# A change to a kernel

A Trainium2 kernel in Tile. Each change is traced through the code before it is run; then its result is given, and at the end why.

## The inputs

From the reference program:

~~~python
D_MODEL = 1024
BATCH = 1
SEQ = 512
DEPTH = 1
N_HEADS = 8
HEAD_DIM = 64
V_DIM = 2 * HEAD_DIM
QK_WIDTH = N_HEADS * 2 * HEAD_DIM
ATTN_WIDTH = N_HEADS * V_DIM
LRU_WIDTH = D_MODEL
LRU_BLOCKS = 8
LRU_BLOCK = LRU_WIDTH // LRU_BLOCKS
CONV_WIDTH = 4
LRU_C = 8.0
D_FF = 4 * D_MODEL
N_BUCKETS = 32
MAX_DISTANCE = 128
Q_BLOCK = 128
EPS = 1e-6
IN_WIDTH = 3 * QK_WIDTH // 2 * 0 + QK_WIDTH + QK_WIDTH + ATTN_WIDTH + 2 * LRU_WIDTH + 2 * D_MODEL
kernel_name = 'hybrid_diffattn_rglru_gated_block'
_drawn_inputs = setup_inputs
def setup_inputs(seed: int = 0) -> dict:
    key = jax.random.key(seed)
    ks = jax.random.split(key, 24)
    f32 = jnp.float32
    nrm = lambda k, shape, scale: jax.random.normal(k, shape, f32) * scale
    gain = lambda k, shape: 1.0 + 0.05 * jax.random.normal(k, shape, f32)
    x = jax.random.normal(ks[0], (BATCH, SEQ, D_MODEL), f32)
    u = jax.random.uniform(ks[15], (DEPTH, LRU_WIDTH), f32, minval=0.9, maxval=0.999)
    a0 = u ** (1.0 / LRU_C)
    lru_lambda = jnp.log(a0) - jnp.log1p(-a0)
    return {
        'x': x,
        'norm_mix_g': gain(ks[1], (DEPTH, D_MODEL)),
        'w_in': nrm(ks[2], (DEPTH, D_MODEL, IN_WIDTH), D_MODEL ** -0.5),
        'q_norm_g': gain(ks[3], (DEPTH, HEAD_DIM)),
        'k_norm_g': gain(ks[4], (DEPTH, HEAD_DIM)),
        'lambda_q1': nrm(ks[5], (DEPTH, HEAD_DIM), 0.1),
        'lambda_k1': nrm(ks[6], (DEPTH, HEAD_DIM), 0.1),
        'lambda_q2': nrm(ks[7], (DEPTH, HEAD_DIM), 0.1),
        'lambda_k2': nrm(ks[8], (DEPTH, HEAD_DIM), 0.1),
        'subln_g': gain(ks[9], (DEPTH, V_DIM)),
        'conv_w': nrm(ks[10], (DEPTH, CONV_WIDTH, LRU_WIDTH), CONV_WIDTH ** -0.5),
        'conv_b': nrm(ks[11], (DEPTH, LRU_WIDTH), 0.02),
        'w_rg_a': nrm(ks[12], (DEPTH, LRU_BLOCKS, LRU_BLOCK, LRU_BLOCK), LRU_BLOCK ** -0.5),
        'b_rg_a': nrm(ks[13], (DEPTH, LRU_BLOCKS, LRU_BLOCK), 0.02),
        'w_rg_x': nrm(ks[14], (DEPTH, LRU_BLOCKS, LRU_BLOCK, LRU_BLOCK), LRU_BLOCK ** -0.5),
        'b_rg_x': nrm(ks[16], (DEPTH, LRU_BLOCKS, LRU_BLOCK), 0.02),
        'lru_lambda': lru_lambda,
        'w_proj_attn': nrm(ks[17], (DEPTH, ATTN_WIDTH, D_MODEL), ATTN_WIDTH ** -0.5),
        'w_proj_rnn': nrm(ks[18], (DEPTH, LRU_WIDTH, D_MODEL), LRU_WIDTH ** -0.5),
        'w_out': nrm(ks[19], (DEPTH, D_MODEL, D_MODEL), D_MODEL ** -0.5),
        'norm_mlp_g': gain(ks[20], (DEPTH, D_MODEL)),
        'w_up': nrm(ks[21], (DEPTH, D_MODEL, D_FF), D_MODEL ** -0.5),
        'w_down': nrm(ks[22], (DEPTH, D_FF, D_MODEL), D_FF ** -0.5),
        'rel_bias': nrm(ks[23], (N_BUCKETS, N_HEADS), 0.5),
    }
def setup_inputs(seed=0):
    import zlib
    import numpy as np
    out = dict(_drawn_inputs(seed))
    spreads = {}
    factors = {'k_norm_g': 2.701, 'lambda_q1': 64.0, 'lambda_k2': 3.396, 'b_rg_a': 64.0, 'b_rg_x': 39.255}
    for name, (base, spread) in spreads.items():
        noise = np.random.default_rng([zlib.crc32(name.encode()), seed]).standard_normal(out[name].shape)
        drawn = base * np.exp(spread * noise) if base else spread * noise
        out[name] = __import__('jax').numpy.asarray(drawn.astype(out[name].dtype))
    for name, factor in factors.items():
        out[name] = (out[name] * factor).astype(out[name].dtype)
    return out
~~~

## The kernel

This version passes the check below. Parts that the changes do not touch are left out, as marked.

~~~python
import math
from contextlib import ExitStack
import numpy as np
import concourse.bass as bass
import concourse.tile as tile
from concourse import mybir
from concourse.masks import make_identity
from concourse._compat import with_exitstack
F32 = mybir.dt.float32
F32R = mybir.dt.float32r
I32 = mybir.dt.int32
AF = mybir.ActivationFunctionType
ALU = mybir.AluOpType
AX = mybir.AxisListType
ORDER = mybir.DependencyInfo(mybir.DependencyClass.NoSync, mybir.DependencyReason.DATA)
P = 128
S = 512
DM = 1024
NT = S // P
KT = DM // P
NH = 8
DFF = 4096
EPS = 1e-6
LAMBDA_INIT = 0.8 - 0.6 * math.exp(0.0)
NBUCKET = 32
TW = 640
MASKED = -1e30
C_CW, C_CB, C_BA, C_BX, C_LM, C_QG, C_KG, C_SG, C_G1, C_G2 = 0, 32, 40, 48, 56, 64, 65, 66, 67, 75
NSM = 83
@with_exitstack
def tile_block(ctx: ExitStack, tc: tile.TileContext, x, w_in, w_rga, w_rgx, w_pa, w_pr, w_o,
               w_up, w_dn, rel_bias, smalls, lamv, onehot, out):
    nc = tc.nc
    cp = ctx.enter_context(tc.tile_pool(name="cp", bufs=1))
    dp = ctx.enter_context(tc.tile_pool(name="dp", bufs=1, space=bass.MemoryType.DRAM))
    wp = ctx.enter_context(tc.tile_pool(name="wp", bufs=3))
    hp = ctx.enter_context(tc.tile_pool(name="hp", bufs=1))
    sm = ctx.enter_context(tc.tile_pool(name="sm", bufs=4))
    es_ps = ExitStack()
    def psum_pool(name):
        es_ps.close()
        return es_ps.enter_context(tc.tile_pool(name=name, bufs=1, space=bass.MemoryType.PSUM, reuse_waits="tile"))
# ... lines 43 to 45 left out
    class InOrder:
        def __init__(self, engine):
            self.engine = engine
        def __getattr__(self, op):
            f = getattr(self.engine, op)
            def go(*a, **k):
                ins = f(*a, **k)
                i = ins.ins if hasattr(ins, "ins") else ins
                if self.engine in last:
                    tc.add_manual_dep(i, last[self.engine], ORDER, reason="order")
                last[self.engine] = i.name
                return ins
            return go
    V, A, G, T = InOrder(nc.vector), InOrder(nc.scalar), InOrder(nc.gpsimd), nc.tensor
    def psum(tag):
        return pp.tile([P, 512], F32, tag=tag, name=tag, bufs=nb[tag])
    slots = [4]
    class Weights:
        def __init__(self, ahead, raws):
            self.reqs, self.raw, self.units = [], [], []
            self.pos, self.done, self.ahead, self.raws = 0, 0, ahead, raws
        def cols(self, w, c0, k0=0, n=KT):
            for k0 in range(k0, k0 + n, 4):
                self.reqs.append((w[k0 * P:(k0 + 4) * P, c0:c0 + 256], 4))
            return self
        def fetch(self):
            while len(self.raw) < min(len(self.reqs), len(self.units) + self.raws):
                src, a = self.reqs[len(self.raw)]
                raw = wp.tile([P, a, 1024 // a], F32, tag="wraw", name="wraw", bufs=2)
                nc.sync.dma_start(raw, src.rearrange("(k p) c -> p k c", p=P))
                self.raw.append(raw)
        def cast(self, pool=None):
            assert pool or slots[0] > 0
            slots[0] -= 0 if pool else 1
            self.fetch()
            n = len(self.units)
            raw, a = self.raw[n], self.reqs[n][1]
            hi, lo = ((pool or wp).tile([P, a, 1024 // a], F32R, tag=t, name=t, bufs=2 if pool else 4) for t in ("whi", "wlo"))
            A.copy(hi, raw)
            V.tensor_tensor(out=lo, in0=raw, in1=hi.bitcast(F32), op=ALU.subtract)
            self.raw[n] = None
            self.units.append((hi, lo))
            self.fetch()
        def pump(self):
            if slots[0] > 0 and len(self.units) < min(len(self.reqs), self.pos + self.ahead):
                self.cast()
        def get(self):
            if len(self.units) == self.pos:
                self.cast()
            self.pos += 1
            return self.units[self.pos - 1]
        def free(self):
            slots[0] += 1
    def mm3(o, l, r, first, last):
        T.matmul(o, l[0], r[0], start=first, stop=False)
        T.matmul(o, l[0], r[1], start=False, stop=False)
        T.matmul(o, l[1], r[0], start=False, stop=last)
    def split(hi, lo, src, scale=None):
        if scale is None:
            A.copy(hi, src)
            V.tensor_tensor(out=lo, in0=src, in1=hi.bitcast(F32), op=ALU.subtract)
        else:
            A.activation(hi, src, AF.Copy, scale=scale)
            V.scalar_tensor_tensor(out=lo, in0=src, scalar=scale, in1=hi.bitcast(F32), op0=ALU.mult, op1=ALU.subtract)
    def cols_proj(ws, acts, done, by_col=False, nu=2):
        kn = 4 * nu
        going.append(1)
        if by_col:
            us, ps = [ws.get() for _ in range(nu)], []
            for c in range(2):
                cs = slice(c * P, (c + 1) * P)
                ps.append(psum("acc"))
                for k in range(kn):
                    hi, lo = us[k // 4]
                    mm3(ps[c], (hi[:, k % 4, cs], lo[:, k % 4, cs]), acts(k), k == 0, k == kn - 1)
                    if k % 4 == 3:
                        if c == 1:
                            ws.free()
                        else:
                            ws.pump()
                        if c + k == kn:
                            done(ps)
                            going.pop()
                        yield 2.6
            return
        ps = [psum("acc"), psum("acc")]
        for u in range(nu):
            hi, lo = ws.get()
            for k in range(4):
                kk = 4 * u + k
                r = acts(kk)
                for c in range(2):
                    cs = slice(c * P, (c + 1) * P)
                    mm3(ps[c], (hi[:, k, cs], lo[:, k, cs]), r, kk == 0, kk == kn - 1)
                if k == 3:
                    ws.free()
                if kk == kn - 1:
                    done(ps)
                    going.pop()
                ws.pump()
                yield 1.3
    def run(g):
        for _ in g:
            pass
    owed, going = [0.0], []
    def fill_in(filler, amount):
        owed[0] += amount
        while owed[0] > 0:
            got = next(filler, None)
            if got is None:
                owed[0] = 0.0
                break
            owed[0] -= got
    def chain(*gs):
        for g in gs:
            yield from g
    ident = cp.tile([P, P], F32, name="ident")
    make_identity(nc, ident)
    ones = cp.tile([P, 1], F32, name="ones")
    G.memset(ones, 1.0)
    warm = cp.tile([P, 1], F32, name="warm")
    A.activation(warm, ones, AF.Tanh)
    mhalf = cp.tile([P, 16], F32, name="mhalf")
    G.memset(mhalf, -0.5)
    def rstd_of(dst, ss, n, width):
        t = sm.tile([P, width], F32, tag="ms", name="ms")
        V.tensor_scalar(out=t, in0=ss, scalar1=1.0 / n, scalar2=EPS, op0=ALU.mult, op1=ALU.add)
        G.tensor_tensor(out=dst, in0=t, in1=mhalf[:, :width], op=ALU.pow)
    hT = [hp.tile([P, KT, S], F32R, tag=f"hT{j}", name=f"hT{j}") for j in range(2)]
    smt = cp.tile([P, NSM], F32, name="smt")
    def h_act(k):
        return hT[0][:, k, :], hT[1][:, k, :]
    def h_tok(k, t):
        ts = slice(t * P, (t + 1) * P)
        return hT[0][:, k, ts], hT[1][:, k, ts]
    def tok_proj(bank, ws, t):
        b = bank[:, 256 * (t % 2):256 * (t % 2) + 256]
        for k in range(KT):
            w = ws[k // 4]
            mm3(b, h_tok(k, t), (w[0][:, k % 4, :], w[1][:, k % 4, :]), k == 0, k == KT - 1)
            if t == NT - 1 and k % 4 == 3:
                wa.free()
        wa.pump()
    OQ, OK_, OV, OX, OG, OGA, OGR = (j * DM for j in range(7))
# ... lines 190 to 209 left out
    actp = es_act.enter_context(tc.tile_pool(name="actp", bufs=16, side="right", reuse_waits="tile"))
    def unit(name, dt=F32R):
        return actp.tile([P, 2, S], dt, tag="unit", name=name)
    def gate_out(dst, j, ps, rb=None):
        u = unit("gate", F32)
        for c in range(2):
            src = ps[c]
            if rb is not None:
                src = u[:, c, :]
                V.tensor_tensor(out=src, in0=ps[c], in1=rb, op=ALU.mult)
            A.activation(u[:, c, :], src, AF.Tanh, scale=0.5)
            dst[2 * j + c] = u[:, c, :]
    with tc.tile_pool(name="p1", bufs=1) as p1:
        on = p1.tile([P, P], F32, name="on")
        G.memset(on, 1.0)
        zero = p1.tile([P, 256], F32R, name="zero")
# ... lines 226 to 229 left out
        ssq = p1.tile([P, S], F32, name="ssq")
        xT = p1.tile([P, KT, S], F32, name="xT")
        hu = [p1.tile([P, KT, S], F32R, name=f"hu{z}", tag=f"hu{z}") for z in range(2)]
        raws = [[(wp if u else p1).tile([P, 4, 256], F32, name="wraw", tag="wraw", bufs=2) for u in range(2)] for z in range(2)]
# ... lines 234 to 242 left out
        ws = [[[wp.tile([P, 4, 256], F32R, tag=t, name=t, bufs=4) for t in ("whi", "wlo")] for u in range(2)] for z in range(2)]
        ps = [[psum("at"), psum("at")] for z in range(2)]
        for k0, k1 in pieces:
            u, kk = k0 // 4, slice(k0 % 4, (k1 - 1) % 4 + 1)
            for k in range(k0, k1):
                split(hu[0][:, k, :], hu[1][:, k, :], xT[:, k, :], smt[:, C_G1 + k:C_G1 + k + 1])
                if k == k0:
                    for z in range(2):
                        split(ws[z][u][0][:, kk, :], ws[z][u][1][:, kk, :], raws[z][u][:, kk, :])
            for k in range(k0, k1):
                sq = ssq if k == 0 else p1.tile([P, S], F32, tag="sq", name="sq", bufs=2)
# ... lines 254 to 256 left out
        def two(k):
            for z in range(2):
                for c in range(2):
                    w = ws[z][k // 4]
                    cs = slice(c * P, (c + 1) * P)
                    mm3(ps[z][c], (w[0][:, k % 4, cs], w[1][:, k % 4, cs]), (hu[0][:, k, :], hu[1][:, k, :]), k == 0, k == KT - 1)
        for k in range(5):
            two(k)
        slots[0] = 2
        wa.cast()
        pr = psum("at")
        for t in range(NT):
            T.matmul(pr[:, t:t + 1], ssq[:, t * P:(t + 1) * P], ones, start=True, stop=True)
        rs = sm.tile([P, NT], F32, tag="rs4", name="rs4")
        rstd_of(rs, pr[:, :NT], DM, NT)
        dg = p1.tile([P, S], F32, name="dg", tag="sq", bufs=2)
        for t in range(NT):
            A.activation(dg[:, t * P:(t + 1) * P], ident, AF.Copy, scale=rs[:, t:t + 1])
        two(5)
        wa.cast()
        rb = p1.tile([P, S], F32, name="rb")
        gu = cols_proj(wa, lambda k: (hu[0][:, k, :], hu[1][:, k, :]), lambda ps: gate_out(tga, 2, ps, rb))
        pb = psum("acc")
        T.matmul(pb, on, dg, start=True, stop=True)
# ... lines 281 to 284 left out
        for k in range(KT + 1):
            if k < KT:
                (G if k % 3 == 1 else V).tensor_tensor(out=xT[:, k, :], in0=xT[:, k, :], in1=rb, op=ALU.mult)
            if k > 0:
                split(hT[0][:, k - 1, :], hT[1][:, k - 1, :], xT[:, k - 1, :], smt[:, C_G1 + k - 1:C_G1 + k])
                next(gu)
        wa.pump()
        for z in range(2):
            gate_out(tga, z, ps[z], rb)
    qg = cp.tile([P, 1], F32, name="qg")
    V.tensor_scalar(out=qg, in0=smt[:, C_QG:C_QG + 1], scalar1=0.125, scalar2=None, op0=ALU.mult)
    kg = smt[:, C_KG:C_KG + 1]
    sg = cp.tile([P, 1], F32, name="sg")
    V.tensor_scalar(out=sg, in0=smt[:, C_SG:C_SG + 1], scalar1=1.0 - LAMBDA_INIT, scalar2=None, op0=ALU.mult)
    hb = cp.tile([P, 16], F32, name="hb")
    V.tensor_scalar(out=hb, in0=smt[:, C_BA:C_BA + 16], scalar1=0.5, scalar2=None, op0=ALU.mult)
    lneg = cp.tile([P, 1], F32, name="lneg")
    sp = cp.tile([P, 2, KT], F32, name="sp")
    tdram = dp.tile([NH, TW], F32, name="tdram")
    trep = [dp.tile([1, P * TW], F32, name=f"trep{h}", tag=f"trep{h}") for h in range(NH)]
    rdram = dp.tile([NH, S], F32, name="rdram")
    es_at = ExitStack()
    wk = es_at.enter_context(tc.tile_pool(name="wk", bufs=1, reuse_waits="tile"))
    toep = [wk.tile([P, S], F32, tag=f"toep{h}", name=f"toep{h}") for h in range(NH)]
    PT = []
    for half in range(2):
        PT.append([wk.tile([P, 2 + 2 * half, 256], F32R, name=f"pt{half}{z}", tag=f"pt{half}{z}") for z in range(2)])
        for z in range(2):
            G.memset(PT[half][z][:, 1 + 2 * half, 0:P].bitcast(F32), 0.0)
    def work(name):
        return wk.tile([P, S], F32, tag="pe", name=name, bufs=5)
    def bias_table():
        parts = ((0, 512), (512, 128))
        ohs = []
        for c0, n in parts:
            o = work("oh")
            nc.sync.dma_start(o[:64, :n], onehot[:, c0:c0 + n])
            ohs.append(o)
        rb = sm.tile([64, 32], F32, name="rbt", tag="rbt", bufs=1)
        G.memset(rb, 0.0)
# ... lines 325 to 340 left out
    def lam_diff(lt):
        lv = lt[:, :256].rearrange("p (a b c) -> p a b c", a=2, b=2)
        pv = lt[:, 256:384].rearrange("p (a c) -> p a c", a=2)
        V.tensor_tensor(out=pv, in0=lv[:, :, 0, :], in1=lv[:, :, 1, :], op=ALU.mult)
        t2 = lambda n: sm.tile([P, 2], F32, name=n, tag=n, bufs=1)
        ls, le = t2("ls"), t2("le")
        V.tensor_reduce(out=ls, in_=pv, axis=AX.X, op=ALU.add)
        A.activation(le, ls, AF.Exp)
        V.scalar_tensor_tensor(out=lneg, in0=le[:, 1:2], scalar=-LAMBDA_INIT, in1=le[:, 0:1], op0=ALU.add, op1=ALU.subtract)
    def softplus():
        lam = smt[:, C_LM:C_LM + KT]
        t8 = lambda n: sm.tile([P, KT], F32, name=n, tag=n, bufs=1)
        ab, e, den, s, s2, po, tmp, mx = (t8(n) for n in ("ab", "e", "den", "s", "s2", "po", "tmp", "mxl"))
        V.tensor_scalar(out=mx, in0=lam, scalar1=-1.0, scalar2=0.0, op0=ALU.mult, op1=ALU.max)
        V.memset(po, 1.0 / 17.0)
        A.activation(ab, lam, AF.Abs)
        A.activation(e, ab, AF.Exp, scale=-1.0)
        yield
        V.tensor_scalar(out=den, in0=e, scalar1=2.0, scalar2=None, op0=ALU.add)
# ... lines 360 to 362 left out
        V.tensor_tensor(out=s, in0=e, in1=tmp, op=ALU.mult)
        yield
        V.tensor_tensor(out=s2, in0=s, in1=s, op=ALU.mult)
        yield
        for j in range(7, -1, -1):
            V.tensor_tensor(out=tmp, in0=po, in1=s2, op=ALU.mult)
            yield
            V.tensor_scalar(out=po, in0=tmp, scalar1=1.0 / (2 * j + 1), scalar2=None, op0=ALU.add)
            yield
        V.tensor_tensor(out=tmp, in0=po, in1=s, op=ALU.mult)
        yield
        V.scalar_tensor_tensor(out=den, in0=tmp, scalar=2.0, in1=mx, op0=ALU.mult, op1=ALU.add)
        yield
        V.tensor_scalar(out=sp[:, 0, :], in0=den, scalar1=-4.0, scalar2=None, op0=ALU.mult)
        V.tensor_scalar(out=sp[:, 1, :], in0=den, scalar1=2.0, scalar2=None, op0=ALU.mult)
        yield
    def qkv_pair(j, qk, v):
        def proj(o, bank):
            ws = [wa.get(), wa.get()]
            for t in range(NT):
                if t % 2 == 0:
                    bank.append(psum("acc"))
                tok_proj(bank[t // 2], ws, t)
                yield 2.6
        def normed_a(b, qn):
            n = wk.tile([P, S], F32, tag="qn", name="qn", bufs=4)
            A.activation(n, b, AF.Square)
            ss = sm.tile([P, 8], F32, tag="ss8", name="ss8")
            V.tensor_reduce(out=ss, in_=n.rearrange("p (g d) -> p g d", g=8), axis=AX.X, op=ALU.add)
            rs = sm.tile([P, 8], F32, tag="rs8", name="rs8")
            rstd_of(rs, ss, 64, 8)
            qn.append(n)
            return b, n, rs
        def normed_b(b, n, rs):
            V.tensor_tensor(out=n.rearrange("p (g d) -> p g d", g=8), in0=b.rearrange("p (g d) -> p g d", g=8),
                            in1=rs.rearrange("p (g o) -> p g o", o=1).broadcast_to([P, 8, 64]), op=ALU.mult)
        def turn(qi, qn, gsc, hh):
            ps = psum("at")
            for t in range(NT):
                c0 = 256 * (t % 2) + P * hh
                T.transpose(out=ps[:, t * P:(t + 1) * P], in_=qn[t // 2][:, c0:c0 + P], identity=ident)
            d = unit("qkT")
            split(d[:, 0, :], d[:, 1, :], ps, gsc)
            qk[hh, qi] = d
        banks = {o: [] for o in (OQ, OK_, OV)}
        qn = {o: [] for o in (OQ, OK_)}
        pend, half = [], []
        for o, qi, gsc in ((OQ, 0, qg), (OK_, 1, kg), (OV, None, None)):
            for t, cost in enumerate(proj(o, banks[o])):
                half.append(None)
                ready = half.pop(0) if len(half) > 2 else None
                if ready:
                    normed_b(*ready)
                if t % 2 == 1:
                    b = banks[o][t // 2]
                    if o != OV:
                        half[-1] = normed_a(b, qn[o])
                    else:
                        vt = wk.tile([P, 2, 2, 256], F32R, tag="v", name="v", bufs=4)
                        split(vt[:, 0], vt[:, 1], b.rearrange("p (t c) -> p t c", t=2))
                        v.append(vt)
                if pend and t >= 2:
                    turn(*pend.pop(0))
                    cost += 0.45
                yield cost
                if j == 0 and o == OV and t == 0:
                    lam_diff(lt)
                if j == 0 and o != OQ:
                    next(bt)
            if o != OV:
                pend = [(qi, qn[o], gsc, 0), (qi, qn[o], gsc, 1)]
    def attention(fills, qks, vs, pads):
        st = {}
        def place(s):
            return s // NT, s % NT
        def logits(s):
            h, i = place(s)
            qk = qks[h // 2]
            qT, kT = qk[h % 2, 0], qk[h % 2, 1]
            N = max(256, P * (i + 1))
            lg = [psum("at"), psum("at")]
            for a, (x0, y0) in enumerate(((0, 0), (0, 1), (1, 0))):
                for c in range(2):
                    r = slice(64 * c, 64 * c + 64)
                    T.matmul(lg[c][:, :N], qT[r, x0, i * P:(i + 1) * P], kT[r, y0, :N], start=a == 0, stop=a == 2)
            st[s] = lg
        def soft_a(s):
# ... lines 450 to 452 left out
            mx = sm.tile([P, 2], F32, tag="mx", name="mx")
# ... lines 454 to 457 left out
            nm = sm.tile([P, 2], F32, tag="nm", name="nm")
            V.tensor_scalar(out=nm, in0=mx, scalar1=-1.0, scalar2=None, op0=ALU.mult)
            sums = sm.tile([P, 2], F32, tag="sums", name="sums")
            for c in range(2):
                A.activation(pe[c][:, :n], pe[c][:, :n], AF.Exp, bias=nm[:, c:c + 1], accum_out=sums[:, c:c + 1])
            st[s] = pe, sums
        def soft_b(s):
            n = P * (s % NT + 1)
            pe, sums = st[s]
            rc = sm.tile([P, 2], F32, tag="rc", name="rc")
            V.reciprocal(rc, sums)
            r2 = sm.tile([P, 1], F32, tag="r2", name="r2")
            V.tensor_scalar(out=r2, in0=rc[:, 1:2], scalar1=lneg, scalar2=None, op0=ALU.mult)
            V.tensor_scalar(out=pe[0][:, :n], in0=pe[0][:, :n], scalar1=rc[:, 0:1], scalar2=None, op0=ALU.mult)
            V.scalar_tensor_tensor(out=pe[0][:, :n], in0=pe[1][:, :n], scalar=r2, in1=pe[0][:, :n], op0=ALU.mult, op1=ALU.add)
            st[s] = pe[0]
        def turn(s):
            i = s % NT
            tp = psum("at")
            for b in range(i + 1):
                T.transpose(out=tp[:, b * P:(b + 1) * P], in_=st[s][:, b * P:(b + 1) * P], identity=ident)
            tv = tp[:, :P * (i + 1)].rearrange("p (b q) -> p b q", b=i + 1)
            half, qs = i // 2, slice((i % 2) * P, (i % 2) * P + P)
            pt = PT[half]
            split(pt[0][:, :i + 1, qs], pt[1][:, :i + 1, qs], tv)
        def av(s):
            h, i = place(s)
            half = i // 2
            pt = PT[half]
            if half == 0:
                st["av", h] = psum("at")
            o = st["av", h]
            for k in range(i + 1):
                vt = vs[h // 2][k // 2]
                hh = h % 2
                mm3(o[:, 256 * half:256 * half + 256], (vt[:, 0, k % 2, P * hh:P * hh + P], vt[:, 1, k % 2, P * hh:P * hh + P]),
                    (pt[0][:, k, :], pt[1][:, k, :]), k == 0, k == i)
        def post_a(h):
            o = st["av", h]
            of = wk.tile([P, S], F32, tag="of", name="of", bufs=2)
            sq = wk.tile([P, S], F32, tag="osq", name="osq")
            A.copy(of, o)
            A.activation(sq, o, AF.Square)
            st["of", h] = of, sq
        def post_b(h):
            of, sq = st["of", h]
            ps = psum("at")
            for t in range(NT):
                T.matmul(ps[:, t:t + 1], sq[:, t * P:(t + 1) * P], ones, start=True, stop=True)
            rs = sm.tile([P, NT], F32, tag="rs4", name="rs4")
            rstd_of(rs, ps[:, :NT], P, NT)
            G.dma_start(rdram[h, :].rearrange("(t p) -> p t", p=P), rs)
        def post_c(h):
            rb_ = wk.tile([P, S], F32, tag="osq", name="rb")
            G.dma_start(rb_, rdram[h:h + 1, :].broadcast_to([P, S]))
            st["rb", h] = rb_
        def post_d(h):
            of = st["of", h][0]
            V.tensor_tensor(out=of, in0=of, in1=st["rb", h], op=ALU.mult)
            aT[h] = unit("aT")
            split(aT[h][:, 0, :], aT[h][:, 1, :], of, sg)
        acts = {}
        def at(step, f, *a):
            acts.setdefault(step, []).append((f, a))
        for s in range(NH * NT):
            h, i = place(s)
# ... lines 524 to 535 left out
        for step in sorted(acts):
# ... lines 537 to 539 left out
            if step == 30:
                wa.ahead = wa.raws = 1
            if step == 36:
                wb.fetch()
            if step % (2 * NT) == 0 and j < NH // 2:
                run(fills[j])
                owed[0] = 0.0
            for f, a in sorted(acts[step], key=lambda z: order.index(z[0])):
                f(*a)
            next(bt, None)
            next(spg, None)
            fill_in(fills[min(j + 1, NH // 2)], pads[min(j, NH // 2)])
    def rnn_chunk(j, rp):
        def w2(name, dt=F32, bufs=2):
            return rp.tile([P, S], dt, tag=name, name=name, bufs=bufs)
        graw = rp.tile([P, 2, 2, P], F32, tag="graw", name="graw")
        for z, wsrc in enumerate((w_rga, w_rgx)):
            nc.sync.dma_start(graw[:, z], wsrc[2 * j:2 * j + 2].rearrange("n e f -> e n f"))
        gw = [rp.tile([P, 2, 2, P], F32R, tag=f"gw{z}", name=f"gw{z}") for z in range(2)]
        c1 = math.sqrt(2.0 / math.pi)
        d = [dict() for _ in range(2)]
        both = range(2)
        cw = lambda tap, c: smt[:, C_CW + 8 * tap + 2 * j + c:C_CW + 8 * tap + 2 * j + c + 1]
        def conv(px):
            def head():
                split(gw[0], gw[1], graw)
                for c in both:
                    t = 2 * j + c
                    d[c]["xc"] = w2("xc")
                    A.activation(d[c]["xc"], px[c], AF.Identity, scale=cw(3, c), bias=smt[:, C_CB + t:C_CB + t + 1])
            def tap(n):
                sh = 3 - n
                for c in both:
                    xc = d[c]["xc"]
                    V.scalar_tensor_tensor(out=xc[:, sh:], in0=px[c][:, :S - sh], scalar=cw(n, c), in1=xc[:, sh:], op0=ALU.mult, op1=ALU.add)
            def tail():
                for c in both:
                    d[c]["x2"] = w2("xh", F32R), w2("xl", F32R)
                    split(*d[c]["x2"], d[c]["xc"])
            return [head] + [lambda n=n: tap(n) for n in range(3)] + [tail]
        def gelu(pg):
            def a():
                for c in both:
                    d[c]["q"] = w2("q")
                    A.activation(d[c]["q"], pg[c], AF.Square)
                for c in both:
                    V.tensor_scalar(out=d[c]["q"], in0=d[c]["q"], scalar1=0.044715 * c1, scalar2=c1, op0=ALU.mult, op1=ALU.add)
            def b():
                for c in both:
                    V.tensor_tensor(out=d[c]["q"], in0=pg[c], in1=d[c]["q"], op=ALU.mult)
                for c in both:
                    A.activation(d[c]["q"], d[c]["q"], AF.Tanh)
            def e():
                for c in both:
                    V.scalar_tensor_tensor(out=d[c]["q"], in0=d[c]["q"], scalar=1.0, in1=pg[c], op0=ALU.add, op1=ALU.mult)
            return [a, b, e]
        def gates():
            for c in both:
                t = 2 * j + c
                th = []
                for z in range(2):
# ... lines 601 to 603 left out
                    A.activation(tt, ps, AF.Tanh, scale=0.5, bias=hb[:, 8 * z + t:8 * z + t + 1])
                    th.append(tt)
                d[c]["th"] = th
                ae = d[c]["ae"] = w2("ae")
                A.activation(ae, th[0], AF.Exp, scale=sp[:, 0, t:t + 1], bias=sp[:, 0, t:t + 1])
                A.activation(th[0], th[0], AF.Tanh, scale=sp[:, 1, t:t + 1], bias=sp[:, 1, t:t + 1])
        def lru():
            def a():
                for c in both:
                    w, ae = d[c]["th"][0], d[c]["ae"]
                    V.scalar_tensor_tensor(out=w, in0=ae, scalar=1.0, in1=w, op0=ALU.add, op1=ALU.mult)
            def b():
                for c in both:
                    w, ae = d[c]["th"][0], d[c]["ae"]
                    V.scalar_tensor_tensor(out=ae, in0=w, scalar=2.0, in1=w, op0=ALU.subtract, op1=ALU.mult)
                for c in both:
                    A.activation(d[c]["ae"], d[c]["ae"], AF.Sqrt, scale=-0.25)
            def e():
                for c in both:
                    V.scalar_tensor_tensor(out=d[c]["th"][1], in0=d[c]["th"][1], scalar=1.0, in1=d[c]["xc"], op0=ALU.add, op1=ALU.mult)
            def f():
                for c in both:
                    w = d[c]["th"][0]
                    A.activation(w, w, AF.Identity, scale=-1.0, bias=ones)
            def g():
                for c in both:
                    V.tensor_tensor(out=d[c]["th"][1], in0=d[c]["th"][1], in1=d[c]["ae"], op=ALU.mult)
            def h():
                for c in both:
                    V.tensor_tensor_scan(out=d[c]["ae"], data0=d[c]["th"][0], data1=d[c]["th"][1], initial=0.0, op0=ALU.mult, op1=ALU.add)
            def i():
                for c in both:
                    V.scalar_tensor_tensor(out=d[c]["q"], in0=d[c]["q"], scalar=0.5, in1=d[c]["ae"], op0=ALU.mult, op1=ALU.mult)
            def k():
                for c in both:
                    t = 2 * j + c
                    R[t] = rp.tile([P, 2, S], F32R, tag="R", name="R", bufs=8)
                    split(R[t][:, 0, :], R[t][:, 1, :], d[c]["q"])
            return [e, a, b, f, g, h, i, k]
        return conv, gelu, gates, lru
    def gate(dst, js):
        for j in js:
            yield from cols_proj(wa, h_act, lambda ps: gate_out(dst, j, ps), nb["at"] == 5)
    def y_attn():
        for j in range(4):
            def done(ps, j=j):
                for c in range(2):
                    d = tga[2 * j + c]
                    V.scalar_tensor_tensor(out=d, in0=d, scalar=1.0, in1=ps[c], op0=ALU.add, op1=ALU.mult)
            yield from cols_proj(wa, lambda k: (aT[k][:, 0, :], aT[k][:, 1, :]), done)
    def y_rnn(mh):
        for j in range(4):
            def done(ps, j=j):
                for c in range(2):
                    t = 2 * j + c
                    m = tgr[t]
                    V.scalar_tensor_tensor(out=m, in0=m, scalar=1.0, in1=ps[c], op0=ALU.add, op1=ALU.mult)
                    V.tensor_tensor(out=m, in0=m, in1=tga[t], op=ALU.add)
                    mT[t] = mh[0][:, t, :], mh[1][:, t, :]
                    split(mT[t][0], mT[t][1], m, 0.5)
            yield from cols_proj(wb, lambda k: (R[k][:, 0, :], R[k][:, 1, :]), done)
    ga = chain(gate(tga, [3]), gate(tgr, range(4)))
    bt = bias_table()
    next(bt)
    lt = work("lt")
    nc.sync.dma_start(lt[:, :256].rearrange("p (a b c) -> p a b c", a=2, b=2),
# ... lines 670 to 672 left out
    attention([qkv_pair(j, qks[j], vs[j]) for j in range(4)] + [ga], qks, vs, [3.6] * 4 + [2.8])
    while going:
        next(ga)
    wb.pump()
    es_at.close()
    pp = psum_pool("ppb")
    nb = {"acc": 6, "at": 2}
    with tc.tile_pool(name="rp", bufs=1, reuse_waits="tile") as rp:
# ... lines 681 to 683 left out
        def tick(cost):
            fill_in(fill, cost * 0.35)
            spare[0] += 1
            while side and spare[0] > 0:
                spare[0] -= 1
                side.pop(0)()
            spare[0] = min(spare[0], 1)
        keep = []
        pend = None
        for j in range(4):
            conv, gelu, gates, lru = rnn_chunk(j, rp)
            for n, cost in enumerate(cols_proj(wb, h_act, keep.append)):
                if pend and n == 2:
                    pend[0]()
                    side.extend(pend[1]())
                    pend = None
                tick(cost)
            side[:0] = conv(keep.pop())
            for cost in cols_proj(wb, h_act, keep.append):
                tick(cost)
            side.extend(gelu(keep.pop()))
            pend = gates, lru
        tick(2.6)
        pend[0]()
        side.extend(pend[1]())
        wa.ahead = 2
        while side:
            tick(4.0)
        run(fill)
        wb.ahead, wb.raws = 3, 2
        mh = [hp.tile([P, KT, S], F32R, tag=f"hT{j}", name=f"mT{j}") for j in range(2)]
        run(y_rnn(mh))
    es_act.close()
    pp = psum_pool("ppc")
    nb = {"acc": 8}
    fin = ctx.enter_context(tc.tile_pool(name="fin", bufs=1, reuse_waits="tile"))
    x2 = fin.tile([P, KT, S], F32, name="x2")
    for k in range(0, KT, 2):
        nc.sync.dma_start(x2[:, k:k + 2, :], x[k * P:(k + 2) * P, :].rearrange("(k p) s -> p k s", p=P))
    onesr = fin.tile([P, P], F32R, name="onesr")
    r2 = fin.tile([P, S], F32, name="r2")
    scratch = fin.tile([P, 6, S], F32, tag="us", name="scratch", bufs=2)
    G.memset(scratch[:, 0, :P], 1.0)
    V.tensor_copy(onesr, scratch[:, 0, :P])
    ssq = scratch[:, 1, :]
    def form_tile(name):
        return fin.tile([P, 4, 256], F32, tag="fa", name=name, bufs=2)
    def split_raw(fa, dst):
        split(dst[:, 0, 0:3], dst[:, 1, 0:3], fa[:, 0:3])
    def sums(fa):
        fs = fin.tile([P, 4, 256], F32, tag="fs", name="fs")
        G.tensor_tensor(out=fs[:, 0], in0=fa[:, 3], in1=fa[:, 2], op=ALU.subtract)
        G.tensor_tensor(out=fs[:, 1], in0=fs[:, 0], in1=fa[:, 0], op=ALU.subtract)
        G.tensor_tensor(out=fs[:, 2], in0=fa[:, 0], in1=fa[:, 3], op=ALU.subtract)
        G.tensor_tensor(out=fs[:, 3], in0=fa[:, 1], in1=fs[:, 1], op=ALU.add)
        return fs
    def split_sums(fs, dst):
        split(dst[:, 0, 3:7], dst[:, 1, 3:7], fs)
    h2s = [fin.tile([P, 2, 7, 256], F32R, tag=f"h2s{j}", name=f"h2s{j}") for j in range(4)]
    owing = []
    def merged(j):
        def done(ps):
            fa = form_tile("h2f")
            for c in range(2):
                t = 2 * j + c
                V.tensor_tensor(out=x2[:, t, :], in0=ps[c], in1=x2[:, t, :], op=ALU.add)
                dst = fa[:, 0:4:3, :] if c == 0 else fa[:, 1:3, :]
                A.activation(dst, x2[:, t, :].rearrange("p (h s) -> p h s", h=2), AF.Copy, scale=smt[:, C_G2 + t:C_G2 + t + 1])
            split_raw(fa, h2s[j])
            fs = sums(fa)
            owing.append(lambda: split_sums(fs, h2s[j]))
            for c in range(2):
                t = 2 * j + c
                sq = ssq if t == 0 else scratch[:, 2 + t % 2, :]
                A.activation(sq, x2[:, t, :], AF.Square)
                if t:
                    G.tensor_tensor(out=ssq, in0=ssq, in1=sq, op=ALU.add)
        return cols_proj(wb, lambda k: mT[k], done)
    PRODUCTS = {"M1": 0, "M2": 1, "M4": 2, "M5": 3, "M6": 4, "M7": 5, "M3": 6}
    TAIL = ("M6", "M5", "M7", "M3", "M4")
    units, steps = [], []
    for ch in range(4):
        for kind in ("up", "down"):
            u0 = len(units)
            for m in range(4):
                units.append((kind, ch, m))
            full, most, rest = range(4), range(3), range(3, 4)
            rows = []
            if kind == "down" or ch == 0:
                rows += [(u0, p, most) for p in ("M1", "M2", "M5")] + [(u0 + 1, p, most) for p in ("M1", "M2")]
                rows += [(u0, p, rest) for p in ("M1", "M2")] + [(u0 + 1, p, rest) for p in ("M1", "M2")]
                rows += [(u0, p, rest if p == "M5" else full) for p in TAIL] + [(u0 + 1, p, full) for p in TAIL]
            else:
                rows += [(u, p, full) for u in (u0, u0 + 1) for p in ("M1", "M2") + TAIL]
            rows += [(u, p, full) for u in (u0 + 2, u0 + 3) for p in ("M1", "M2") + TAIL]
            steps += rows
    ops = list(dict.fromkeys((u, p) for u, p, _ in steps))
    raw, tsum, cast_of, finished, banks, acts = {}, {}, {}, set(), {}, {}
    n_cast, n_load, n_add = [0], [0], [0]
    OPS = 8
    def blocks(v):
        kind, ch, m = units[v]
        w = w_up[:, 1024 * ch + 256 * m:1024 * ch + 256 * m + 256] if kind == "up" else w_dn[1024 * ch:1024 * ch + 1024, 256 * m:256 * m + 256]
        w = w.rearrange("(k two p) (h c) -> two h p k c", two=2, p=P, h=2)
        return w[0, 0], w[0, 1], w[1, 0], w[1, 1]
    def load(v):
        b11, _, b21, b22 = blocks(v)
        t = [fin.tile([P, 4, P], F32, tag="rb", name=n, bufs=6) for n in ("b11", "b21", "b22")]
        ts = wp.tile([P, 2, 4, P], F32, tag="wraw", name="t13", bufs=2)
        nc.sync.dma_start(ts[:, 0], b11)
        nc.sync.dma_start(ts[:, 1], b22)
        for d, s in zip(t, (b11, b21, b22)):
            nc.sync.dma_start(d, s)
        raw[v] = t + [ts]
    def add(v):
        b12 = blocks(v)[1]
        for z in range(2):
            G.dma_start(raw[v][3][:, z], b12, accum_op=ALU.add)
    def cast(n):
        v, p = ops[n]
        b11, b21, b22, ts = raw[v]
        if p == "M6":
            t = tsum[v] = fin.tile([P, 2, 4, P], F32, tag="t24", name="t24")
            V.tensor_tensor(out=t[:, 0], in0=ts[:, 0], in1=b22, op=ALU.add)
            V.tensor_tensor(out=t[:, 1], in0=t[:, 0], in1=b21, op=ALU.add)
        src = {"M1": b11, "M2": b21, "M3": b22, "M5": ts[:, 0], "M7": ts[:, 1]}.get(p)
        if src is None:
            src = tsum[v][:, 0 if p == "M6" else 1]
        o = wp.tile([P, 2, 4, P], F32R, tag=("whi", "wlo")[n % 2], name="op", bufs=4)
        split(o[:, 0], o[:, 1], src)
        cast_of[v, p] = o
    def pump(limit, most=2):
        while n_load[0] < len(units) and (len(wb.units) + 1 - len(wb.reqs) >= n_load[0] or len(wb.units) == len(wb.reqs)) and (
                n_load[0] < 2 or all((n_load[0] - 2, p) in cast_of for p in PRODUCTS)):
            load(n_load[0])
            n_load[0] += 1
        for _ in range(most):
            n = n_cast[0]
            if n >= len(ops) or n >= limit or (n >= OPS and ops[n - OPS] not in finished):
                return
            v, p = ops[n]
            while n_add[0] <= v or (n_add[0] == v + 1 < n_load[0] and p == "M5") or (n_add[0] < 2 == n_load[0]):
                add(n_add[0])
                n_add[0] += 1
            cast(n)
            n_cast[0] += 1
    clk, due = [0.0], []
    def later(us, f):
        due.append((clk[0] + us, f))
    def tick(us):
        clk[0] += us
        for d in sorted(due, key=lambda d: d[0]):
            if d[0] <= clk[0]:
                due.remove(d)
                d[1]()
    def up_out(v, p, X, Y, Z):
        ch, m = units[v][1:]
        if p == "M1":
            acts[v] = form_tile("uf")
        fa = acts[v]
        if p == "M1":
            A.copy(fa[:, 0], Y)
        elif p == "M2":
            V.tensor_tensor(out=fa[:, 0], in0=X, in1=fa[:, 0], op=ALU.add)
        elif p == "M6":
            A.copy(fa[:, 1], Y)
        elif p == "M5":
            A.copy(fa[:, 2], Z)
        elif p == "M7":
            V.tensor_tensor(out=fa[:, 2], in0=fa[:, 2], in1=Y, op=ALU.subtract)
        elif p == "M3":
            V.tensor_tensor(out=fa[:, 1], in0=Z, in1=fa[:, 1], op=ALU.subtract)
            A.activation(fa[:, 0:3], fa[:, 0:3], AF.Relu)
            G.tensor_tensor(out=fa[:, 0:3], in0=fa[:, 0:3], in1=fa[:, 0:3], op=ALU.mult)
        elif p == "M4":
            A.activation(fa[:, 3], Y, AF.Relu)
            G.tensor_tensor(out=fa[:, 3], in0=fa[:, 3], in1=fa[:, 3], op=ALU.mult)
            u = hp.tile([P, 2, 7, 256], F32R, tag=f"hT{m}", name=f"us{m}") if m < 2 else fin.tile([P, 2, 7, 256], F32R, tag="us", name=f"us{m}", bufs=2)
            us[m] = u
            fs = sums(fa)
            later(2.0 if m == 3 else 4.0, lambda: split_raw(fa, u))
            later(4.3 if m == 3 else 8.0, lambda: split_sums(fs, u))
    us = [None] * 4
    def down_out(v, p, X, Y, Z):
        ch, m = units[v][1:]
        for q, ps, c, h, op in (("M1", Y, 0, 0, ALU.add), ("M2", X, 0, 0, ALU.add), ("M6", Y, 1, 0, None), ("M5", Z, 1, 1, ALU.add),
                                ("M7", Y, 1, 1, None), ("M3", Z, 1, 0, ALU.add), ("M4", Y, 0, 1, ALU.add)):
            if q == p:
                o = x2[:, 2 * m + c, 256 * h:256 * h + 256]
                if op is None:
                    V.tensor_tensor(out=o, in0=o, in1=ps, op=ALU.subtract)
                else:
                    V.tensor_tensor(out=o, in0=ps, in1=o, op=op)
        if ch == 3:
            for q, c, h in (("M2", 0, 0), ("M7", 1, 1), ("M3", 1, 0), ("M4", 0, 1)):
                if q == p:
                    s = slice(256 * h, 256 * h + 256)
                    o = x2[:, 2 * m + c, s]
                    V.tensor_tensor(out=o, in0=o, in1=r2[:, s], op=ALU.mult)
                    nc.sync.dma_start(out[(2 * m + c) * P:(2 * m + c + 1) * P, s], o)
    def norm2():
        s2 = [fin.tile([P, 4, 256], F32R, tag="fa", name="s2", bufs=2) for _ in range(1)][0]
        hi, lo = s2[:, 0:2].rearrange("p a b -> p (a b)"), s2[:, 2:4].rearrange("p a b -> p (a b)")
        split(hi, lo, ssq)
        ps = psum("acc")
        T.matmul(ps, onesr, hi, start=True, stop=False)
        T.matmul(ps, onesr, lo, start=False, stop=True)
        m = scratch[:, 4, :]
        V.tensor_scalar(out=m, in0=ps, scalar1=1.0 / DM, scalar2=EPS, op0=ALU.mult, op1=ALU.add)
        later(2.0, lambda: V.reciprocal(r2, m))
        for t in range(KT):
            later(4.0 + 1.5 * t, lambda t=t: V.tensor_tensor(out=x2[:, t, :], in0=x2[:, t, :], in1=m, op=ALU.mult))
    for j in range(4):
        for n, _ in enumerate(merged(j)):
            if n == 0 and owing:
                owing.pop(0)()
            pump(2 * slots[0] if len(wb.units) == len(wb.reqs) else 0)
    pump(8, 3)
    owing.pop(0)()
    seen = {}
    for s, (v, p, pairs) in enumerate(steps):
        kind, ch, m = units[v]
        if v not in banks:
            banks[v] = [psum("acc")[:, :256] for _ in range(3)]
        X, Y, Z = banks[v]
        b = {"M2": X, "M5": Z, "M3": Z}.get(p, Y)
        src = h2s if kind == "up" else us
        while (v, p) not in cast_of:
            pump(len(ops), 1)
        o = cast_of[v, p]
        f = PRODUCTS[p]
        for i in pairs:
            a = src[i]
            k = seen[v, p] = seen.get((v, p), 0) + 1
            first = k == 1 and p in ("M1", "M2", "M5")
            for n, (l, r) in enumerate(((0, 0), (0, 1), (1, 0))):
                T.matmul(b, o[:, l, i], a[:, r, f], start=first and n == 0, stop=k == 4 and n == 2, skip_group_check=True)
        tick(0.36 * len(pairs))
        if seen[v, p] == 4:
            finished.add((v, p))
            (up_out if kind == "up" else down_out)(v, p, X, Y, Z)
        if s == 16:
            norm2()
        pump(len(ops))
    es_ps.close()
def _onehot():
    d = 511 - np.arange(TW)
    n = np.maximum(d, 0)
    nf = np.maximum(n, 1).astype(np.float32)
    large = 16 + (np.log(nf / np.float32(16)) / np.float32(math.log(8.0)) * np.float32(16)).astype(np.int32)
    b = np.where(n < 16, n, np.minimum(large, NBUCKET - 1))
    oh = np.zeros((64, TW), np.float32)
    for y in range(TW):
        oh[b[y] if d[y] >= 0 else NBUCKET, y] = 1.0
    return oh
def kernel(**inputs):
    import concourse.bacc as _bacc
    from concourse.bass_utils import run_bass_kernel_spmd as _run
    g = {k: np.asarray(v) for k, v in inputs.items()}
    pt = lambda a: a.reshape(-1, KT, P).transpose(2, 0, 1).reshape(P, -1)
    smalls = np.concatenate([
        pt(g["conv_w"][0]), pt(g["conv_b"]), pt(g["b_rg_a"].reshape(1, DM)), pt(g["b_rg_x"].reshape(1, DM)), pt(g["lru_lambda"]),
        np.tile(g["q_norm_g"][0], 2).reshape(P, 1), np.tile(g["k_norm_g"][0], 2).reshape(P, 1), g["subln_g"][0].reshape(P, 1), pt(g["norm_mix_g"]), pt(g["norm_mlp_g"])], axis=1)
# ... lines 947 to 952 left out
    for name, a in ins.items():
        a = np.ascontiguousarray(a)
        arrays[f"in_{name}_dram"] = a
        args.append(nc.dram_tensor(f"in_{name}_dram", a.shape, mybir.dt.from_np(a.dtype), kind="ExternalInput").ap())
    args.append(nc.dram_tensor("out_0_dram", (DM, S), F32, kind="ExternalOutput").ap())
# ... lines 958 to 962 left out
~~~

## The check

Each version is built for the chip and then run in the instruction-level simulator with its race detector on. The run must end, and the outputs must be finite and agree with the reference within bounds. A version can fail by a data race, a semaphore race, a deadlock, NaN or inf, wrong values, a read of memory that it has not written, or a refusal by the build. The simulator fills memory that was never written with NaN and refuses most reads of bytes that still belong to an earlier tile. Tile gives a tile its slot at its first write; tiles of one tag take their slots in the order in which the code first writes them, while other ready work may be reordered; a deadlock over slots is found when the kernel is built. The race detector takes semaphore waits and drains, with what follows from them, as order. Queue order serves between TensorE's matmuls and transposes, except in the row-tile case below; on another engine it does not order a compute instruction's write after an earlier compute instruction's read, whatever the distance. It also counts as data races, when nothing orders them, two engines on one PSUM bank and 32-partition quadrant, reads included; two matmuls from different row tiles of one tiling mode into one bank and quadrant; and two Pool instructions in which different Q7 cores both read or both write the same 16 partitions, the cores being counted from each operand's start partition. A wait on an engine's compute instruction covers its earlier compute instructions. Most reads of SBUF or PSUM bytes last written under another tensor's name are refused, padding included.

## Change 1, to the kernel above

~~~diff
--- before.py
+++ after.py
@@ -730,12 +730,12 @@
         return fin.tile([P, 4, 256], F32, tag="fa", name=name, bufs=2)
     def split_raw(fa, dst):
         split(dst[:, 0, 0:3], dst[:, 1, 0:3], fa[:, 0:3])
-    def sums(fa):
+    def sums(fa, E):
         fs = fin.tile([P, 4, 256], F32, tag="fs", name="fs")
-        G.tensor_tensor(out=fs[:, 0], in0=fa[:, 3], in1=fa[:, 2], op=ALU.subtract)
-        G.tensor_tensor(out=fs[:, 1], in0=fs[:, 0], in1=fa[:, 0], op=ALU.subtract)
-        G.tensor_tensor(out=fs[:, 2], in0=fa[:, 0], in1=fa[:, 3], op=ALU.subtract)
-        G.tensor_tensor(out=fs[:, 3], in0=fa[:, 1], in1=fs[:, 1], op=ALU.add)
+        E.tensor_tensor(out=fs[:, 0], in0=fa[:, 3], in1=fa[:, 2], op=ALU.subtract)
+        E.tensor_tensor(out=fs[:, 1], in0=fs[:, 0], in1=fa[:, 0], op=ALU.subtract)
+        E.tensor_tensor(out=fs[:, 2], in0=fa[:, 0], in1=fa[:, 3], op=ALU.subtract)
+        E.tensor_tensor(out=fs[:, 3], in0=fa[:, 1], in1=fs[:, 1], op=ALU.add)
         return fs
     def split_sums(fs, dst):
         split(dst[:, 0, 3:7], dst[:, 1, 3:7], fs)
@@ -750,7 +750,7 @@
                 dst = fa[:, 0:4:3, :] if c == 0 else fa[:, 1:3, :]
                 A.activation(dst, x2[:, t, :].rearrange("p (h s) -> p h s", h=2), AF.Copy, scale=smt[:, C_G2 + t:C_G2 + t + 1])
             split_raw(fa, h2s[j])
-            fs = sums(fa)
+            fs = sums(fa, V if j == 3 else G)
             owing.append(lambda: split_sums(fs, h2s[j]))
             for c in range(2):
                 t = 2 * j + c
@@ -799,19 +799,27 @@
         b12 = blocks(v)[1]
         for z in range(2):
             G.dma_start(raw[v][3][:, z], b12, accum_op=ALU.add)
-    def cast(n):
+    half = []
+    def cast_lo():
+        while half:
+            key, o, src = half.pop(0)
+            V.tensor_tensor(out=o[:, 1], in0=src, in1=o[:, 0].bitcast(F32), op=ALU.subtract)
+            cast_of[key] = o
+    def cast_hi(n):
         v, p = ops[n]
         b11, b21, b22, ts = raw[v]
-        if p == "M6":
-            t = tsum[v] = fin.tile([P, 2, 4, P], F32, tag="t24", name="t24")
-            V.tensor_tensor(out=t[:, 0], in0=ts[:, 0], in1=b22, op=ALU.add)
-            V.tensor_tensor(out=t[:, 1], in0=t[:, 0], in1=b21, op=ALU.add)
+        ahead = next((u for u, q in ops[n:n + 3] if q == "M6" and u not in tsum), None)
+        if ahead is not None and all(ops.index((u, "M4")) < n for u in tsum):
+            a11, a21, a22, as_ = raw[ahead]
+            t = tsum[ahead] = fin.tile([P, 2, 4, P], F32, tag="t24", name="t24")
+            V.tensor_tensor(out=t[:, 0], in0=as_[:, 0], in1=a22, op=ALU.add)
+            V.tensor_tensor(out=t[:, 1], in0=t[:, 0], in1=a21, op=ALU.add)
         src = {"M1": b11, "M2": b21, "M3": b22, "M5": ts[:, 0], "M7": ts[:, 1]}.get(p)
         if src is None:
             src = tsum[v][:, 0 if p == "M6" else 1]
         o = wp.tile([P, 2, 4, P], F32R, tag=("whi", "wlo")[n % 2], name="op", bufs=4)
-        split(o[:, 0], o[:, 1], src)
-        cast_of[v, p] = o
+        A.copy(o[:, 0], src)
+        half.append(((v, p), o, src))
     def pump(limit, most=2):
         while n_load[0] < len(units) and (len(wb.units) + 1 - len(wb.reqs) >= n_load[0] or len(wb.units) == len(wb.reqs)) and (
                 n_load[0] < 2 or all((n_load[0] - 2, p) in cast_of for p in PRODUCTS)):
@@ -819,13 +827,14 @@
             n_load[0] += 1
         for _ in range(most):
             n = n_cast[0]
+            cast_lo()
             if n >= len(ops) or n >= limit or (n >= OPS and ops[n - OPS] not in finished):
                 return
             v, p = ops[n]
             while n_add[0] <= v or (n_add[0] == v + 1 < n_load[0] and p == "M5") or (n_add[0] < 2 == n_load[0]):
                 add(n_add[0])
                 n_add[0] += 1
-            cast(n)
+            cast_hi(n)
             n_cast[0] += 1
     clk, due = [0.0], []
     def later(us, f):
@@ -841,6 +850,7 @@
         if p == "M1":
             acts[v] = form_tile("uf")
         fa = acts[v]
+        E = V if m == 3 else G
         if p == "M1":
             A.copy(fa[:, 0], Y)
         elif p == "M2":
@@ -853,16 +863,22 @@
             V.tensor_tensor(out=fa[:, 2], in0=fa[:, 2], in1=Y, op=ALU.subtract)
         elif p == "M3":
             V.tensor_tensor(out=fa[:, 1], in0=Z, in1=fa[:, 1], op=ALU.subtract)
-            A.activation(fa[:, 0:3], fa[:, 0:3], AF.Relu)
-            G.tensor_tensor(out=fa[:, 0:3], in0=fa[:, 0:3], in1=fa[:, 0:3], op=ALU.mult)
+            later(0.5, lambda: relu2(fa[:, 0:3], fa[:, 0:3], E))
         elif p == "M4":
-            A.activation(fa[:, 3], Y, AF.Relu)
-            G.tensor_tensor(out=fa[:, 3], in0=fa[:, 3], in1=fa[:, 3], op=ALU.mult)
+            relu2(fa[:, 3], Y, E)
             u = hp.tile([P, 2, 7, 256], F32R, tag=f"hT{m}", name=f"us{m}") if m < 2 else fin.tile([P, 2, 7, 256], F32R, tag="us", name=f"us{m}", bufs=2)
             us[m] = u
-            fs = sums(fa)
-            later(2.0 if m == 3 else 4.0, lambda: split_raw(fa, u))
-            later(4.3 if m == 3 else 8.0, lambda: split_sums(fs, u))
+            got = []
+            later(0.5, lambda: got.append(sums(fa, E)))
+            split_later((1.0, 1.5) if m == 3 else (3.0, 4.5), lambda: fa[:, 0:3], u, 0)
+            split_later((2.0, 3.0) if m == 3 else (8.0, 9.5), lambda: got[0], u, 3)
+    def relu2(dst, src, E):
+        A.activation(dst, src, AF.Relu)
+        E.tensor_tensor(out=dst, in0=dst, in1=dst, op=ALU.mult)
+    def split_later(when, src, dst, f0):
+        f = slice(f0, 3 if f0 == 0 else 7)
+        later(when[0], lambda: A.copy(dst[:, 0, f], src()))
+        later(when[1], lambda: V.tensor_tensor(out=dst[:, 1, f], in0=src(), in1=dst[:, 0, f].bitcast(F32), op=ALU.subtract))
     us = [None] * 4
     def down_out(v, p, X, Y, Z):
         ch, m = units[v][1:]
~~~

### Trace

1. The hunks, in order.
 - `sums(fa, E)`: the four additions go to engine `E`. Tags `fs` (1 buffer) and `fa` (2 buffers).
 - `merged`: E is V for j == 3, otherwise G.
 - `cast` becomes `cast_hi` plus `cast_lo`. The low half is queued in `half` and `cast_of` is set with it. The `t24` sums (1 buffer) are formed up to two operands ahead. Tags `whi`/`wlo`, `rb`, `wraw`.
 - `pump`: `cast_lo()` at the head of each trip.
 - `up_out`: E by m. The relu of M3 is delayed 0.5. The `sums` of M4 is delayed 0.5. The splits of `fa` come at 3.0 and 4.5 (1.0 and 1.5 for m == 3), those of `fs` at 8.0 and 9.5 (2.0 and 3.0). New `relu2` and `split_later`; touches `fa`, `fs`, `us`.

2. `merged`, j == 3 on V. Could the V write of the fourth `fs` stand before the V read of the third? `if n == 0 and owing: owing.pop(0)()` emits the split for j = 2 at the first yield of `merged(3)`, while `done` runs in the last unit. The read comes first on V. Operands are F32 in SBUF, legal for V.

3. `cast_lo`/`cast_hi`. Can `while (v, p) not in cast_of: pump(len(ops), 1)` spin for ever? Each trip calls `cast_lo()` before the return test, so a pending half always gets its entry, even when `n >= len(ops)` or `ops[n - OPS] not in finished`. The loop ends.

4. `t24`. The first indices in `ops` are u0 M1, M2, M5, u1 M1, M2, u0 M6 (5), M7, and then M3 and M4 (8 at M4, to be recounted).
 - At n = 3, `ops[3:6]` holds u0 M6, `tsum` is empty, and `raw[0]` has been loaded and added to. The sums form there.
 - For a linear unit such as u2, M6 lies two after M1, so the window opens at M1, after `add(v)`.
 - For u4, M6 is five after M1 and the window opens at u5's M1, with v = 5, so `raw[4]` is ready.

5. The M4 index recounted: M6 5, M7 6, M3 7, M4 8, since M5 is already at index 2. Then u1 has M6 9, M5 10, M7 11, M3 12, M4 13, and u2 starts at 14.
 - At n = 7 the window holds u1 M6, but `ops.index((0,"M4")) < n` is 8 < 7, false. At n = 9 it is true, so `tsum[1]` exists when M6 needs it.
 - By then `cast_hi` and `cast_lo` have emitted both readers of the old `t24` for M4. With one buffer, V's first write waits only on reads emitted earlier. No KeyError and no cycle.

6. Raw slots. `load(v)` needs all seven products of v - 2 in `cast_of`, which is now set only after the low half, so every reader is emitted before the reload. At the up/down border, `raw[5]` is needed three operands after u4's M1, and `pump` takes two per call with its load check at each call, so one call falls in between. That closes.

7. Timing of the first MLP chunk. Each full row costs `tick(0.36 * len(pairs))` = 1.44. Rows by s: 0 to 4 are `most`, 5 to 8 `rest`, 9 u0 M6, 10 u0 M5 rest, 11 u0 M7, 12 u0 M3, 13 u0 M4, 14 u1 M6, 15 u1 M5, 16 u1 M7, 17 u1 M3, 18 u1 M4. Let T be the clock when u0's M4 is handed to `up_out` at s = 13. After s = 14 the clock is T + 1.44, after 15 T + 2.88, after 16 T + 4.32, after 17 T + 5.76.

8. M3 then M4: `later(0.5, relu2)` falls in the tick of the M4 row, before `up_out(M4)`. The `sums` follow one tick later. All four quarters of `fa` are written before they are read.

9. The `fa` slots. First writes in order: four `h2f`, `uf` of u0 (M1 completes at s = 5), `uf` of u1 (s = 7), and then `s2` of `norm2()`, called `if s == 16`. With two buffers, u0 and u1 hold both when `s2` comes. Are all readers of u0's tile emitted by then?
 - Before the change `split_raw(fa, u)` was due at T + 4.0, inside the tick that reaches T + 4.32, so both halves preceded `norm2`.
 - After it, the high copy is due at T + 3.0 (emitted at T + 4.32), but `split_later((3.0, 4.5), ...)` puts the V subtract, which reads `fa[:, 0:3]`, at T + 4.5. That is emitted only in the tick of s = 17.
 - u1's tile is no help, since its M3 and M4 are still to come.

10. Does the late reader depend on `s2`? `norm2` runs `split(hi, lo, ssq)`: `A.copy(hi, src)` is the first write of `s2`, then V subtracts, reading `hi`. V is an `InOrder`: `tc.add_manual_dep(i, last[self.engine], ORDER, ...)` chains each V instruction to the one before. The subtract reading u0's `fa` is therefore ordered after the V subtract of `s2`. That one needs `A.copy(hi, ...)`, which needs a `fa` slot, which needs the release of u0's tile, which needs the subtract. The cycle is closed: `s2` copy → slot of u0 → V low split of u0 → V low split of `s2` → `s2` copy. u1's tile cannot break it: its remaining readers and writers on A and V are also chained behind these.

11. `fs`, for the rest. u1's `sums` on G are emitted at T + 8.64, ahead of u0's `fs` low split at T + 10.08. G waits there, while nothing on V or A in between needs a later G result, so it is not a cycle. For m == 3, V's `sums` come a tick after the 9.5 split of m == 2 (10.08 for seven rows), so the reads precede the write.

12. `us[3]` in the down rows: the splits are emitted at 1.08, 2.16 and 3.24 after M4, and the first `rest` row is issued at 5.4. Written in time.

13. Weighing. Casting, sums and `us` hold. The `fa` slot at s = 16 misses by 0.18 on the kernel's own clock (4.32 against 4.5) and does so on every schedule, because emission order and the chains are fixed. The slot cycle should be met when the kernel is built, before any simulated value. The forecast is a deadlock.

Verdict before the run: it deadlocks (chance of passing: 4 in 100).

### Result

The version deadlocked.

~~~text
DeadlockException: Deadlock detected!
Tile b22_5806 (needed by I-5812, InstDMACopy from kernel.py::796) is waiting for a slot of tag 'rb' of pool 'fin' (bufs=6); all of that tag's slots are held by b11_5693, b11_5804, b21_5694, b21_5805, b22_5589, b22_5695.
Tile s2_5759 (needed by I-5760, InstTensorCopy from kernel.py::52) is waiting for a slot of tag 'fa' of pool 'fin' (bufs=2); all of that tag's slots are held by uf_5578, uf_5605.
Tile t13_5958 (needed by I-5959, InstDMACopy from kernel.py::793) is waiting for a slot of tag 'wraw' of pool 'wp' (bufs=2); all of that tag's slots are held by t13_5696, t13_5807.
If the tiles on a line above must be live at the same time, raise bufs= for their tag or give some of them another tag.
  line 974, in kernel: with tile.TileContext(nc) as tc:
~~~

## Trying a fix

Steps 9 and 10 found this fault: `s2_5759` waits for tag `fa` (`bufs=2`), held by `uf_5578` (u0) and `uf_5605` (u1). The `rb` and `wraw` lines are likely consequences. The repair must emit u0's low split by 4.32, keeping the delays and the engine choice.

~~~diff
--- before.py
+++ after.py
@@ -871,5 +871,5 @@
             got = []
             later(0.5, lambda: got.append(sums(fa, E)))
-            split_later((1.0, 1.5) if m == 3 else (3.0, 4.5), lambda: fa[:, 0:3], u, 0)
+            split_later((1.0, 1.5) if m == 3 else (3.0, 4.0), lambda: fa[:, 0:3], u, 0)
             split_later((2.0, 3.0) if m == 3 else (8.0, 9.5), lambda: got[0], u, 3)
     def relu2(dst, src, E):
~~~

Both readers now fall in the tick of s = 16, before `norm2`, so u0's slot is free for `s2`; `uf` of u2 at s = 19 can take the slot of `s2`. No tile grows. The remaining risk is `fs`: u1's sums on G wait for u0's low split at s = 20, but the next `add` on G comes at s = 21, so no cycle is expected. A pass is likely. Chance of passing: 88 in 100.

The patched version passed the check.

The pass confirms that the `fa` cycle is gone and that the `fs` order holds in the check; the patched version was not run on a chip. The patch cures the fault. "keeping the delays" is too broad: for m < 3 both `fa` halves now fall in the tick to 4.32, so the row between them is given up. Calling `norm2` at s = 17 is another place, untested.

## Why change 1 failed

The rule is that of slots: a tile's first write waits for a slot, and no read that frees this slot may be ordered after that write. `fa` has `bufs=2`, and `InOrder` chains the V instructions in emission order. In the passing kernel `split_raw` of u0 was due at T + 4.0, so both halves were emitted before `norm2` at T + 4.32.

On a chip. The build stops while the instructions are being ordered, so no program exists and nothing reaches a chip.

The trace in hindsight. Steps 9 and 10 decided it, and both hold. The recounts agree: u0's M4 at s = 13, u1's M1 at s = 7, index 8 for u0's M4 in `ops`, and 5.4 for the first `rest` row of the down pass. The patched version keeps the `cast_lo`, `t24` and `fs` code, so its pass settles the doubts of steps 3 to 6 and the doubt of step 11 about G waiting for u0's `fs`, as far as the check goes. The trace named no second fault and rested on no left-out line.

To carry over. When a change delays a read of a tile, list the later first writes under the same tag and check whether the delayed read is still emitted before the one that needs its slot. Here V, A and G are each chained in emission order, so a read emitted after that first write can close a cycle. It does so only where some order leads from that write to the read: u1's `sums` are emitted before u0's `fs` low split, whose slot they need, and the patched version passed.
